# A change to a kernel

A Trainium2 kernel in raw Bass. Each change is traced through the code before it is run; then its result is given, and at the end why.

## The inputs

From the reference program:

~~~python
D_MODEL = 1024
BATCH = 1
SEQ = 256
DEPTH = 1
DEC_BATCH = 1
DEC_SEQ = 1024
PAST_LEN = 512
GRID_W = 64
HEAD_DIM = 64
N_Q_HEADS = 8
N_KV_HEADS = 2
Q_GROUP = N_Q_HEADS // N_KV_HEADS
ATTN_Q_W = N_Q_HEADS * HEAD_DIM
ATTN_KV_W = N_KV_HEADS * HEAD_DIM
Q_BLOCK = 128
ROPE_THETA = 10000.0
DN_HEADS = 8
DN_DK = 64
DN_DV = 64
DN_QK_W = DN_HEADS * DN_DK
DN_V_W = DN_HEADS * DN_DV
DN_CONV = 5
DN_CHUNK = 64
D_FF = -(-8 * D_MODEL // (3 * 256)) * 256
EPS = 1e-6
IN_WIDTHS = (ATTN_Q_W, ATTN_KV_W, ATTN_KV_W, DN_QK_W, DN_QK_W, DN_V_W, DN_V_W,
             2 * DN_HEADS, 2 * DN_HEADS, D_MODEL, D_MODEL)
IN_W = sum(IN_WIDTHS)
kernel_name = 'hybrid_gqa_gdn_prefix_diffusion_step'
_drawn_inputs = setup_inputs
def setup_inputs(seed: int = 0) -> dict:
    key = jax.random.key(seed)
    ks = jax.random.split(key, 32)
    nrm = lambda k, shape, s: jax.random.normal(k, shape, jnp.float32) * s
    dt = jax.random.uniform(ks[13], (DEPTH, 2, DN_HEADS), jnp.float32, 0.001, 0.1)
    return {
        'x_prompt': nrm(ks[0], (BATCH, SEQ, D_MODEL), 1.0),
        'x_sample': nrm(ks[1], (DEC_BATCH, DEC_SEQ, D_MODEL), 1.0),
        'cache_k': nrm(ks[2], (DEC_BATCH, DEPTH, PAST_LEN, N_KV_HEADS, HEAD_DIM), 1.0),
        'cache_v': nrm(ks[3], (DEC_BATCH, DEPTH, PAST_LEN, N_KV_HEADS, HEAD_DIM), 1.0),
        'state_fwd': nrm(ks[4], (DEC_BATCH, DEPTH, DN_HEADS, DN_DK, DN_DV), 0.1),
        'state_bwd': nrm(ks[5], (DEC_BATCH, DEPTH, DN_HEADS, DN_DK, DN_DV), 0.1),
        'c': nrm(ks[6], (DEC_BATCH, D_MODEL), 1.0),
        'c_ctx': nrm(ks[7], (D_MODEL,), 1.0),
        'w_ada': nrm(ks[8], (DEPTH, D_MODEL, 6 * D_MODEL), 0.5 * D_MODEL ** -0.5),
        'b_ada': nrm(ks[9], (DEPTH, 6 * D_MODEL), 0.02),
        'norm1_g': 1.0 + nrm(ks[10], (DEPTH, D_MODEL), 0.1),
        'w_in': nrm(ks[11], (DEPTH, D_MODEL, IN_W), D_MODEL ** -0.5),
        'q_norm_g': 1.0 + nrm(ks[12], (DEPTH, HEAD_DIM), 0.1),
        'k_norm_g': 1.0 + nrm(ks[14], (DEPTH, HEAD_DIM), 0.1),
        'conv_w': nrm(ks[15], (DEPTH, DN_CONV, 2 * DN_QK_W + DN_V_W), DN_CONV ** -0.5),
        'a_log': jnp.log(jax.random.uniform(ks[16], (DEPTH, 2, DN_HEADS), jnp.float32, 1.0, 16.0)),
        'dt_bias': jnp.log(jnp.expm1(dt)),
        'dn_norm_g': 1.0 + nrm(ks[17], (DEPTH, DN_DV), 0.1),
        'w_pa': nrm(ks[18], (DEPTH, ATTN_Q_W, D_MODEL), ATTN_Q_W ** -0.5),
        'w_pb': nrm(ks[19], (DEPTH, DN_V_W, D_MODEL), DN_V_W ** -0.5),
        'w_o': nrm(ks[20], (DEPTH, D_MODEL, D_MODEL), D_MODEL ** -0.5),
        'norm2_g': 1.0 + nrm(ks[21], (DEPTH, D_MODEL), 0.1),
        'w_gate': nrm(ks[22], (DEPTH, D_MODEL, D_FF), D_MODEL ** -0.5),
        'w_up': nrm(ks[23], (DEPTH, D_MODEL, D_FF), D_MODEL ** -0.5),
        'w_down': nrm(ks[24], (DEPTH, D_FF, D_MODEL), D_FF ** -0.5),
    }
def setup_inputs(seed=0):
    import zlib
    import numpy as np
    out = dict(_drawn_inputs(seed))
    spreads = {}
    factors = {'cache_k': 8.0,
     'cache_v': 8.0,
     'state_fwd': 8.0,
     'state_bwd': 28.817,
     'q_norm_g': 8.0,
     'dn_norm_g': 5.401}
    for name, (base, spread) in spreads.items():
        noise = np.random.default_rng([zlib.crc32(name.encode()), seed]).standard_normal(out[name].shape)
        drawn = base * np.exp(spread * noise) if base else spread * noise
        out[name] = jnp.asarray(drawn.astype(out[name].dtype))
    for name, factor in factors.items():
        out[name] = (out[name] * factor).astype(out[name].dtype)
    return out
~~~

## The kernel

This version passes the check below. Parts that the changes do not touch are left out, as marked.

~~~python
from contextlib import ExitStack
import numpy as np
import concourse.bass as bass
from concourse import mybir
F32 = mybir.dt.float32
F32R = mybir.dt.float32r
I32 = mybir.dt.int32
ACT = mybir.ActivationFunctionType
ALU = mybir.AluOpType
AX_X = mybir.AxisListType.X
P = 128
D = 1024
KT = D // P
CTX, LAT = 256, 1024
T = CTX + LAT
NT = T // P
GN = 320
# ... lines 18 to 30 left out
PADDED = T + 8
HT = T // 2
# ... lines 33 to 41 left out
def ada_and_norm(nc, io, keep, h_hi, h_lo):
    with ExitStack() as ctx:
        sb = lambda n, s, d=F32: ctx.enter_context(nc.sbuf_tensor(n, s, d))
        sem = lambda n: ctx.enter_context(nc.semaphore(n))
# ... lines 46 to 61 left out
        x_in = [sem(f"x_in{i}") for i in range(NT)]
# ... lines 63 to 234 left out
def split_product(nc, out, w_hi, w_lo, a_hi, a_lo, ks, first=True, last=True):
    for n, k in enumerate(ks):
        for q, (w, a) in enumerate(((w_hi, a_hi), (w_hi, a_lo), (w_lo, a_hi))):
            ins = nc.tensor.matmul(out, w(k), a(k), start=(first and n == 0 and q == 0), stop=(last and n == len(ks) - 1 and q == 2))
    return ins
def in_projection(nc, io, keep, tab, h_hi, h_lo):
    with ExitStack() as ctx:
        sb = lambda n, s, d=F32: ctx.enter_context(nc.sbuf_tensor(n, s, d))
        sem = lambda n: ctx.enter_context(nc.semaphore(n))
        ROWS, DR0 = NT * NH, CONV_TILES + 1
        raw, whi, wlo = keep["w_raw"], keep["w_hi"], keep["w_lo"]
# ... lines 246 to 263 left out
        ps = [ctx.enter_context(nc.psum_tensor(f"proj_ps{i}", [P, 512], F32)) for i in range(8)]
# ... lines 265 to 271 left out
        w_in = keep["w_in_sems"]
        stored = [sem("stored0"), sem("stored1")]
# ... lines 274 to 280 left out
        rows_done, squared, summed, rooted, inverse, rows_scaled, v_rows, cols_done, cols_out = (
            sem(n) for n in ("rows_done", "squared", "summed", "rooted", "inverse", "rows_scaled", "v_rows", "cols_done", "cols_out"))
# ... lines 283 to 348 left out
        def evacuate(copy, g, t, p, conv, done):
            pieces = segments(g * GN, (g + 1) * GN) if conv else [(g * GN, (g + 1) * GN, 0)]
            src = ps[4 * p + g] if conv else ps[g]
# ... lines 352 to 367 left out
        def _(act):
            cp = lambda o, s: nc.scalar.activation(o, s, ACT.Copy)
            def split_hi(t, p, arrivals, wait=True):
# ... lines 371 to 457 left out
        def _(dve):
# ... lines 459 to 494 left out
            def split_lo(t, p, wait=True):
# ... lines 496 to 499 left out
            def conv(i, first):
                for p in range(2):
# ... lines 502 to 515 left out
                    for c in range(CONV):
                        src = padded[:, p, c:c + PADDED - 4]
# ... lines 518 to 532 left out
            def scaled(j):
# ... lines 534 to 567 left out
        def _(pe):
# ... lines 569 to 624 left out
            def cols(j, n):
# ... lines 626 to 629 left out
                for m in range(4):
                    src = qn(j)[:, m * P:(m + 1) * P] if n == 0 else tile[:, j % 2, m * P:(m + 1) * P]
# ... lines 632 to 658 left out
def delta_scan(nc, io, keep, tab, h_hi, h_lo):
    with ExitStack() as ctx:
        sb = lambda n, s, d=F32: ctx.enter_context(nc.sbuf_tensor(n, s, d))
        sem = lambda n: ctx.enter_context(nc.semaphore("d_" + n))
# ... lines 663 to 669 left out
        XB = sb("x_base", [P, 2, NH, P], F32R)
# ... lines 671 to 674 left out
        XX = sb("x_inv", [P, 2, 2, H4, P], F32R)
# ... lines 676 to 684 left out
        A = [ctx.enter_context(nc.psum_tensor(f"bank_A{e}", [P, 512], F32)) for e in range(2)]
# ... lines 686 to 701 left out
        LV = list(range(4, LEVELS))
# ... lines 703 to 709 left out
        half = lambda h: slice(64 * (h % 2), 64 * (h % 2) + 64)
# ... lines 711 to 755 left out
        def _(sp):
            def load_kq(u):
                src = io["delta_t"][tile(u)][:, 1024:2048].rearrange("p (t n) -> p t n", t=2)
                sp.dma_start(kq[:, u % 4], src).then_inc(kq_in[u % 4], 16)
            def load_kv(u):
                src = io["delta_t"][tile(u)][:, 0:1024].rearrange("p (t n) -> p t n", t=2)
                sp.dma_start(kv[:, u % 2], src).then_inc(kv_in[u % 2], 16)
            def load_rows(u):
                for c in range(2):
                    if has(u - 2):
                        sp.wait_ge(e["a_out"], a_index["k", u - 2, c, 1] + 1)
                    src = io["g_rows"][u % 2, tile(u), 4 * c:4 * c + 4].rearrange("h n -> (h n)").partition_broadcast(P)
# ... lines 768 to 787 left out
            def store(u):
                sp.wait_ge(e["o_ready"], u + 1)
                sp.dma_start(io["o_rows"][u % 2, tile(u)], ost[:, u % 2]).then_inc(o_stored[u % 2], 16)
# ... lines 791 to 870 left out
        def _(pool):
# ... lines 872 to 891 left out
            def body(u):
                if has(u - 1):
                    decayed(u - 1)
                if has(u + 1):
                    k = u + 1
                    for c in range(2):
                        pool.wait_ge(e["a_out"], a_index["k", k, c, 1] + 1)
                        if has(u - 1):
                            pool.wait_ge(e["a_ps"], a_index["y", u - 1, LV[-1], c] + 1)
                        nc.gpsimd.tensor_tensor(NI[:, k % 2, c], NTf[:, k % 4, c], idn(keep["ident"][:]), ALU.add).then_inc(e["ni_ready"], 1)
                if has(u + 3):
                    k = u + 3
                    for c in range(2):
                        pool.wait_ge(e["exp_ready"], 2 * k + c + 1)
                        nc.gpsimd.tensor_tensor(DT[:, k % 2, c], DT[:, k % 2, c], idn(keep["tri"][:, k % 2]), ALU.mult).then_inc(e["di_ready"], 1)
                    for c in range(2):
                        pool.wait_ge(e["di_ready"], 2 * k + c + 1)
                        if has(u - 1):
                            pool.wait_ge(e["a_ps"], a_index["r", u - 1, c] + 1)
                        nc.gpsimd.tensor_tensor(NTf[:, k % 4, c], DT[:, k % 2, c], idn(keep["offdiag"][:]), ALU.mult).then_inc(e["ds_ready"], 1)
                        pool.wait_ge(e["ds_ready"], 2 * k + c + 1)
                        nc.gpsimd.tensor_tensor(NTf[:, k % 4, c], NTf[:, k % 4, c], col(k, NEGB_AT + 4 * c, 4).unsqueeze(2).to_broadcast([P, H4, P]), ALU.mult).then_inc(e["nb_ready"], 1)
# ... lines 914 to 916 left out
        def _(act):
            def split_hi(t):
# ... lines 919 to 946 left out
            def body(u):
                for i, lv in enumerate(LV):
                    fill(u, 3 * i)
                    for c in range(2):
                        if has(u):
                            act.wait_ge(e["z_ps"], z_index[u, lv, c] + 1)
                            nc.scalar.activation(XX[:, c].rearrange("p t h i -> p t (h i)"), BC[c][:], ACT.Copy).then_inc(e["x_ready"], 1)
                        fill(u, 3 * i + 1 + c)
                    if has(u + 1) and lv == LV[1]:
                        inverse_pair(u + 1)
                    if has(u + 3) and lv in (LV[1], LV[2]):
                        decay(u + 3, lv - LV[1])
                for s in range(3 * len(LV), SLOTS):
                    fill(u, s)
# ... lines 961 to 963 left out
        def _(dve):
            def split_lo(t):
# ... lines 966 to 997 left out
            def products(k, c):
                dve.wait_ge(e["nb_ready"], 2 * k + c + 1)
                n, d = NTf[:, k % 4, c], DT[:, k % 2, c]
                for odd in range(2):
                    a = a_index["k", k, c, odd]
                    ps = A[a % 2][:].rearrange("p (h t i) -> p h t i", h=2, t=2)
# ... lines 1004 to 1033 left out
            def body(u):
                for i, lv in enumerate(LV):
                    if has(u):
                        for c in range(2):
                            a = a_index["y", u, lv, c]
                            dve.wait_ge(e["a_ps"], a + 1)
                            nc.vector.tensor_tensor(Y[:, c], bank(a), idn(keep["levels"][:, lv - LV[0], u % 2]), ALU.mult).then_inc(e["a_out"], 1)
                    if has(u - 1):
                        recur(u - 1, REC_AT[lv])
                    if has(u + 1) and i < 2:
                        diagonal(u + 1, BASE_ROWS[2 * i])
                        diagonal(u + 1, BASE_ROWS[2 * i + 1])
                    fill(u, 3 * i)
                    for c in range(2):
                        if has(u + 2) and (lv, c) in K_AT:
                            products(u + 2, K_AT[lv, c])
                        fill(u, 3 * i + 1 + c)
                for c in range(2):
                    if has(u):
                        a = a_index["r", u, c]
                        dve.wait_ge(e["a_ps"], a + 1)
                        nc.vector.tensor_tensor(Y[:, c], bank(a), idn(keep["ident"][:]), ALU.add).then_inc(e["a_out"], 1)
                    if has(u - 1) and c == 0:
                        recur(u - 1, 3)
                    fill(u, 3 * len(LV) + c)
                for c in range(2):
                    if has(u):
                        dve.wait_ge(e["xr_ps"], 2 * u + c + 1)
                        nc.vector.tensor_tensor(WT[:, c], bankB(c), XX[:, c, 1].bitcast(F32), ALU.add).then_inc(e["w_ready"], 1)
                    if has(u - 1) and c == 0:
                        recur(u - 1, 4)
                    fill(u, 3 * len(LV) + 2 + c)
# ... lines 1066 to 1072 left out
        def _(pe):
# ... lines 1074 to 1079 left out
            def fill(u, s):
                for t, g, lo, hi in pieces[u, s]:
# ... lines 1082 to 1088 left out
                    for i in range(lo, hi):
                        k, part = divmod(i, 3)
# ... lines 1091 to 1095 left out
            def recur(u, c):
                if c in (0, 2):
                    operand, done = ((kT, "ks_ps"), None, (qT, "qs_ps"))[c]
# ... lines 1099 to 1135 left out
            def body(u):
                for i, lv in enumerate(LV):
                    src = (lambda x, c, m: XB[:, x, 4 * c + m]) if lv == LV[0] else (lambda x, c, m: XX[:, c, x, m])
# ... lines 1139 to 1197 left out
def gate_and_keys(nc, io, keep, K2, Vs, Qh, Ql):
    with ExitStack() as ctx:
        sb = lambda n, s, d=F32: ctx.enter_context(nc.sbuf_tensor(n, s, d))
        sem = lambda n: ctx.enter_context(nc.semaphore(n))
# ... lines 1202 to 1217 left out
        of = sb("o_fwd", [P, NT, 512])
# ... lines 1219 to 1224 left out
        z_in, z_act, added, squared, summed, small, scaled, o_turned, gated = (
            sem(n) for n in ("z_in", "z_act", "o_added", "o_squared", "o_summed", "o_small", "o_scaled", "o_turned", "o_gated_s"))
        o_in = [sem(f"o_in{j}") for j in range(5)]
# ... lines 1228 to 1329 left out
        def _(act):
            cp = lambda o, s: nc.scalar.activation(o, s, ACT.Copy)
# ... lines 1332 to 1374 left out
        def _(dve):
# ... lines 1376 to 1420 left out
            dve.wait_ge(summed, NT)
# ... lines 1422 to 1425 left out
            for g in range(2):
                for j0 in range(0, KTILES, 4):
# ... lines 1428 to 1430 left out
                    nc.vector.tensor_tensor(low, t_ps[n % 2][64:128, 0:w], low.bitcast(F32), ALU.subtract).then_inc(k_lo, 1)
                    n += 1
            for c in range(2):
                dve.wait_ge(q_hi, c + 1)
                nc.vector.tensor_tensor(flat(Ql[:, 0, 4 * c:4 * c + 4]), q_ps(1 + c), flat(Qh[:, 0, 4 * c:4 * c + 4]).bitcast(F32), ALU.subtract).then_inc(q_lo, 1)
# ... lines 1436 to 1438 left out
def attend(nc, io, keep, w, K2, Vs, Qh, Ql):
    with ExitStack() as ctx:
        sb = lambda n, s, d=F32: ctx.enter_context(nc.sbuf_tensor("t_" + n, s, d))
# ... lines 1442 to 1449 stand in the diff
        for t, _, _ in UNITS:
            base.append(base[-1] + per_unit(t))
        NP_ = base[-1]
        first_of = [base[4 * t] for t in range(len(TILES))]
# ... lines 1454 to 1477 left out
        names = ("gain_in q_in q_rows q_raw q_squared q_mean q_root q_step dup_done q_hi q_lo scores_done block_maxed neg_max "
                 "exp_done t_done hi_ready lo_ready pv_done inv_ready diag_ready wide_ps wide_ready low_ready sum_ready out_ready").split()
        e = {n: sem(n) for n in names}
        stored = [sem(f"stored{n}") for n in range(2)]
        block = ctx.enter_context(nc.Block())
        flat = lambda a: a.rearrange("p h d -> p (h d)")
        QS = [6 if r else 2 for _, _, _, r in TILES]
# ... lines 1485 to 1499 stand in the diff
        def block_of(x):
            u = unit_of[x]
            k = x - base[u]
            return u, k // 3, k % 3
        def freed_by(x):
            u, _, b = block_of(x)
            return base[u] + 2 * b + 2 if TILES[UNITS[u][0]][3] else base[u] + 1
# ... lines 1507 to 1510 left out
        def exps_slice(u, a, j):
            if TILES[UNITS[u][0]][3]:
                x = base[u] + 3 * a + j // 4
                return pf[:, x % SLOTS, (j % 4) * P:(j % 4) * P + P]
            return pf[:, base[u] % SLOTS, a * CTX + j * P:a * CTX + j * P + P]
        @block.sync
        def _(sp):
            sp.dma_start(qg[:], io["q_gain"]).then_inc(e["gain_in"], 16)
            def load(t):
                row, _, _, rotary = TILES[t]
                if t > 1:
                    sp.wait_ge(e["q_rows"], t - 1)
                sp.dma_start(qin[:], io["proj_t"][0:4, :, row * P:(row + 1) * P].rearrange("m p n -> p m n")).then_inc(e["q_in"], 16)
                if rotary:
                    if t > 1:
                        sp.wait_ge(e["q_step"], steps_to(t))
                    sp.dma_start(rt[:], io["rope_tiles"][row - 2:row - 1].rearrange("o p a d -> p (o a) d")).then_inc(e["q_in"], 16)
            def store(t):
# ... lines 1529 to 1553 stand in the diff
            def m_bank(freed, count):
                if m_last:
                    pe.wait_ge(*m_last.pop())
                m_last.append((freed, count))
# ... lines 1558 to 1569 left out
            def scores(x):
                u, a, b = block_of(x)
                t, g, pr = UNITS[u]
                _, key0, _, rotary = TILES[t]
# ... lines 1574 to 1610 left out
            def body(p):
                if p + LEAD < NP_:
                    scores(p + LEAD)
                if 0 <= p < NP_:
                    turn(p)
                if 0 <= p - LAG < NP_:
                    values(p - LAG)
                for u in units_at(p - 1, inv_at):
                    wide(u)
                for t in prep_at(p, 1):
                    rows(t)
                for t in prep_at(p, 14):
                    twice(t, 0)
                for t in prep_at(p, 16):
                    twice(t, 1)
            positions(body)
        @block.scalar
        def _(act):
            cp = lambda o, s: nc.scalar.activation(o, s, ACT.Copy)
# ... lines 1630 to 1643 left out
            def exps(x):
                u, a, b = block_of(x)
                rotary = TILES[UNITS[u][0]][3]
                act.wait_ge(e["neg_max"], sum(2 if TILES[UNITS[v][0]][3] else 1 for v in range(u)) + a + 1)
# ... lines 1648 to 1655 left out
            def exps_hi(p):
# ... lines 1657 to 1659 left out
                cp(ph[:, p % HL], t_ps[p % 2][:]).then_inc(e["hi_ready"], 1)
            def output_low(u):
# ... lines 1662 to 1664 left out
                cp(flat(tmp[:]), o_ps[64:128, 0:256]).then_inc(e["low_ready"], 1)
            def body(p):
                if 0 <= p + EARLY < NP_:
                    exps(p + EARLY)
                if 0 <= p < NP_:
                    exps_hi(p)
                for u in units_at(p, done_at):
                    output_low(u)
                for t in prep_at(p, 1):
                    raw(t)
                for t in prep_at(p, 4):
                    root(t)
                for t in prep_at(p, 14):
# ... lines 1678 to 1686 stand in the diff
            positions(body)
        @block.gpsimd
        def _(pool):
            over_heads = lambda a: a.unsqueeze(1).to_broadcast([P, NH, HD])
# ... lines 1691 to 1696 left out
            def queries(t):
                rotary, n = TILES[t][3], steps_to(t)
                pick = lambda a, at: a.rearrange("p h (x i) -> p h x i", x=2)[:, :, :, at:at + 16]
                sin = lambda part: rt[:, 1].rearrange("p (x i) -> p x i", x=2)[:, :, 16 * part:16 * part + 16].unsqueeze(1).to_broadcast([P, NH, 2, 16])
# ... lines 1701 to 1712 left out
                for part in range(2):
                    nc.gpsimd.tensor_tensor(pick(qt[:], 16 * part), pick(q1[:], 16 - 16 * part), sin(part), ALU.mult).then_inc(e["q_step"], 1)
# ... lines 1715 to 1721 left out
            def output(u):
# ... lines 1723 to 1725 left out
                if t >= 2:
                    pool.wait_ge(stored[t % 2], 16 * (t // 2))
                nc.gpsimd.tensor_tensor(oT[:, t % 2, 2 * g + pr], u_[:, u % 2], invb[:, u % 2], ALU.mult).then_inc(e["out_ready"], 1)
            def body(p):
                for u in units_at(p, inv_at):
                    diagonal(u)
                for u in units_at(p, done_at):
                    output(u)
                for t in prep_at(p, 2):
# ... lines 1735 to 1743 stand in the diff
            positions(body)
        @block.vector
        def _(dve):
            def mean(t):
# ... lines 1748 to 1751 left out
            def queries_lo(t, c):
                dve.wait_ge(e["q_hi"], 2 * t + c - 1)
                nc.vector.tensor_tensor(flat(Ql[:, t % 3, 4 * c:4 * c + 4]), m_ps[:], flat(Qh[:, t % 3, 4 * c:4 * c + 4]).bitcast(F32), ALU.subtract).then_inc(e["q_lo"], 1)
            def maximum(x):
                u, a, b = block_of(x)
                dve.wait_ge(e["scores_done"], x + 1)
                if TILES[UNITS[u][0]][3]:
# ... lines 1759 to 1766 left out
            def exps_lo(p):
# ... lines 1768 to 1770 left out
                nc.vector.tensor_tensor(pl[:, p % HL], t_ps[p % 2][:], ph[:, p % HL].bitcast(F32), ALU.subtract).then_inc(e["lo_ready"], 1)
# ... lines 1772 to 1793 left out
            def body(p):
                if p + LEAD < NP_:
                    maximum(p + LEAD)
                if 0 <= p < NP_:
                    exps_lo(p)
                for u in units_at(p, done_at):
                    output_sum(u)
                for u in units_at(p, inv_at):
                    inverse(u)
                for u in units_at(p - 1, inv_at):
                    widened(u)
                for t in prep_at(p, 3):
                    mean(t)
                for t in prep_at(p, 14):
                    queries_lo(t, 0)
                for t in prep_at(p, 16):
                    queries_lo(t, 1)
            positions(body)
def attention(nc, io, keep, w, weights, merge):
    with ExitStack() as ctx:
# ... lines 1814 to 1820 left out
        w["o_hi"], w["o_lo"] = sb(merge, "o_hi", [P, KT, HT], F32R), sb(merge, "o_lo", [P, KT, HT], F32R)
        w["x1a"] = sb(merge, "x1_first", [P, KT, HT])
        attend(nc, io, keep, w, K2, Vs, Qh, Ql)
HJ = HT // P
def half_segments(half, lo, hi):
    return [(a - half * HT, b - half * HT, s) for a, b, s in segments(half * HT + lo, half * HT + hi)]
def mix_out(nc, io, keep, w, x1, h_hi, h_lo):
    with ExitStack() as ctx:
        tag = "m_"
        sb = lambda n, s, d=F32: ctx.enter_context(nc.sbuf_tensor(tag + n, s, d))
        sem = lambda n: ctx.enter_context(nc.semaphore(tag + n))
        raw, whi, wlo = w["raw"], w["hi"], w["lo"]
        ring = sb("o_and_norm", [P, 4, HT])
        o_hi, o_lo, x1a = w["o_hi"], w["o_lo"], w["x1a"]
        m_hi = sb("merged_hi", [P, KT, HT], F32R)
        m_lo = sb("merged_lo", [P, KT, HT], F32R)
# ... lines 1837 to 1848 stand in the diff
        x1s = (x1a, x1)
        mod, mod_s = keep["mod"], keep["mod_scale"]
        cp = lambda o, s: nc.scalar.activation(o, s, ACT.Copy)
        groups = lambda p, a: ps[p][:, a:a + 2, 0:GN]
        two = lambda a: a.rearrange("p (g n) -> p g n", g=2)
        tok = lambda s: slice(s * HT, (s + 1) * HT)
# ... lines 1855 to 1870 stand in the diff
                    sp.wait_ge(e["m_lo"], n - 1)
                sp.dma_start(gate[:, n % 2, 0], io["proj_t"][10 + t, :, tok(s)]).then_inc(g_in[n % 2], 16)
                sp.dma_start(gate[:, n % 2, 1], io["proj_t"][18 + t, :, tok(s)]).then_inc(g_in[n % 2], 16)
            for n in range(2):
                load_gates(n)
            for u in range(2, NU):
                s, t = u // N, u % N
                sp.wait_ge(e["lo"], u - 1)
                sp.dma_start(raw[:, u % 2], io["w_mix"][t]).then_inc(w_in[u % 2], 16)
                if t < KT and t >= 2:
# ... lines 1881 to 1891 stand in the diff
                    sp.wait_ge(e["x1_ready"], t + 1)
                    sp.dma_start(io["x1_t"][t], x1a[:, t]).then_inc(e["x_out"], 16)
            for p in range(2):
                sp.wait_ge(e["lo"], NU - 1 + p)
                sp.dma_start(raw[:, p], io["w_up"][p]).then_inc(w["up_in"][p], 16)
            sp.wait_ge(e["x_out"], 16 * KT)
        @block.gpsimd
        def _(pool):
            for n in range(2 * KT):
                pool.wait_ge(e["weighted"], 2 * n + 2)
                nc.gpsimd.tensor_tensor(gate[:, n % 2, 0], gate[:, n % 2, 0], gate[:, n % 2, 1], ALU.add).then_inc(e["summed"], 1)
                pool.wait_ge(e["m_hi"], n + 1)
                nc.gpsimd.tensor_tensor(m_lo[:, n % KT], gate[:, n % 2, 0], m_hi[:, n % KT].bitcast(F32), ALU.subtract).then_inc(e["m_lo"], 1)
        @block.scalar
        def _(act):
            def split_hi(u):
                act.wait_ge(w_in[u % 2], 16 * (u // 2 + 1))
                if u >= 2:
# ... lines 1910 to 1918 stand in the diff
                if m >= 2:
                    act.wait_ge(e["sq_summed"], m - 1)
                nc.scalar.activation(sq[:, m % 2], x1a[:, m], ACT.Square).then_inc(e["x1_sq"], 1)
            def root():
                act.wait_ge(e["norm"], 1)
                nc.scalar.activation(rstd[:, 1], rstd[:, 0], ACT.Sqrt).then_inc(e["norm"], 1)
            def shifted(m):
                act.wait_ge(e["scaled"], m + 1)
# ... lines 1927 to 1932 stand in the diff
                    split_hi(u + 1)
                elif u:
                    act.wait_ge(w["up_in"][0], 16)
                    act.wait_ge(e["done"], NU - 1)
                    cp(whi[:, 0], raw[:, 0]).then_inc(w["up_hi"], 1)
                if t < KT:
                    n = s * KT + t
                    act.wait_ge(g_in[n % 2], 32 * (n // 2 + 1))
                    nc.scalar.activation(gate[:, n % 2], gate[:, n % 2], ACT.Sigmoid).then_inc(e["sig"], 1)
                    act.wait_ge(e["summed"], n + 1)
                    cp(m_hi[:, t], gate[:, n % 2, 0]).then_inc(e["m_hi"], 1)
                elif s == 0:
# ... lines 1945 to 1954 left out
        def _(dve):
            def split_lo(u):
                dve.wait_ge(e["hi"], u + 1)
                if u >= 2:
# ... lines 1959 to 1967 stand in the diff
                nc.vector.tensor_scalar(two(rstd[:, 0]), groups(1, 2), 1.0 / D, EPS, ALU.mult, ALU.add).then_inc(e["norm"], 1)
            def inverse():
                dve.wait_ge(e["norm"], 2)
                nc.vector.reciprocal(rstd[:, 0], rstd[:, 1]).then_inc(e["norm"], 1)
                dve.wait_ge(e["norm"], 3)
            def scaled(m):
                if m >= 2:
                    dve.wait_ge(e["h_lo"], m - 1)
                for lo, hi, seg in half_segments(0, 0, HT):
                    last = nc.vector.scalar_tensor_tensor(xs[:, m % 2, lo:hi], x1a[:, m, lo:hi], mod_s[:, 1, m, seg:seg + 1], rstd[:, 0, lo:hi], ALU.mult, ALU.mult)
                last.then_inc(e["scaled"], 1)
            def low(m):
                dve.wait_ge(e["h_hi"], m + 1)
# ... lines 1981 to 1986 stand in the diff
                    split_lo(u + 1)
                elif u:
                    dve.wait_ge(w["up_hi"], 1)
                    dve.wait_ge(e["done"], NU - 1)
                    nc.vector.tensor_tensor(wlo[:, 0], raw[:, 0], whi[:, 0].bitcast(F32), ALU.subtract).then_inc(w["up_lo"], 1)
                if s == 0 and t >= KT:
                    split_o(t)
                if NORM0 + 4 <= u < NORM0 + 4 + KT:
                    scaled(u - NORM0 - 4)
                dve.wait_ge(e["done"], u + 1)
                if t < KT:
                    n = s * KT + t
                    dve.wait_ge(e["sig"], n + 1)
                    for b in range(2):
# ... lines 2001 to 2008 stand in the diff
                    last.then_inc(e["x1_ready"], 1)
                if u == NORM0:
                    mean()
# ... lines 2012 to 2016 left out
        def _(pe):
            part = lambda a, g: lambda k: a[:, k, g * GN:(g + 1) * GN]
            of = lambda a, p: lambda k: a[:, p, k]
            def sum_of_squares(m):
                pe.wait_ge(e["x1_sq"], m + 1)
                for g in range(2):
                    last = nc.tensor.matmul(ps[1][:, 2 + g, 0:GN], keep["ones"][:], sq[:, m % 2, g * GN:(g + 1) * GN], start=(m == 0), stop=(m == KT - 1))
                last.then_inc(e["sq_summed"], 1)
            for u in range(NU):
                s, t, p = u // N, u % N, u % 2
                pe.wait_ge(e["lo"], u + 1)
                if u >= 2:
                    v = u - 2
                    if v % N < KT:
                        pe.wait_ge(e["weighted"], 2 * gated(v) + 2)
# ... lines 2032 to 2049 stand in the diff
                if u == NORM0:
                    sum_of_squares(KT - 2)
                    sum_of_squares(KT - 1)
def feed_forward(nc, io, keep, w, x1, h_hi, h_lo):
    with ExitStack() as ctx:
        sb = lambda n, s, d=F32: ctx.enter_context(nc.sbuf_tensor("f_" + n, s, d))
        sem = lambda n: ctx.enter_context(nc.semaphore("f_" + n))
        raw, whi, wlo = w["raw"], w["hi"], w["lo"]
        f_hi = sb("ff_hi", [P, FT, HT], F32R)
        f_lo = sb("ff_lo", [P, FT, HT], F32R)
        sg = sb("silu_gate", [P, 2, HT])
        hf = sb("ff_f32", [P, 2, HT])
        xs, rstd = sg[:, 0], sg[:, 1]
        ps = [ctx.enter_context(nc.psum_tensor(f"f_ps{p}", [P, 4, 512], F32)) for p in range(2)]
        names = "hi lo done sig prod f_hi f_lo y_t".split()
        E = [{n: w["up_" + n] if half == 0 and n in ("hi", "lo") else sem(f"{n}{half}") for n in names} for half in range(2)]
        W_IN = [w["up_in"], [sem(f"w_in{p}") for p in range(2)]]
        STORED = [[sem(f"stored{half}{p}") for p in range(2)] for half in range(2)]
        x1_in = [sem(f"x1_in{p}") for p in range(2)]
        x1_sq, sq_summed, norm, scaled, h_hi_new, h_lo_new = (sem(n) for n in "x1_sq sq_summed norm scaled h_hi h_lo".split())
# ... lines 2070 to 2074 left out
        cp = lambda o, s: nc.scalar.activation(o, s, ACT.Copy)
# ... lines 2076 to 2089 left out
        def _(sp):
# ... lines 2091 to 2114 left out
            def store(half, m):
                sp.wait_ge(E[half]["y_t"], m + 1)
                sp.dma_start(io["y_t"][m, :, half * HT:(half + 1) * HT], hf[:, m % 2]).then_inc(STORED[half][m % 2], 16)
# ... lines 2118 to 2146 left out
        def _(act):
            def split_hi(half, t, slot, arrivals, nk=KT, wait=True):
# ... lines 2149 to 2197 left out
        def _(dve):
            def split_lo(half, t, slot, nk=KT, wait=True):
# ... lines 2200 to 2204 left out
                nc.vector.tensor_tensor(wlo[:, slot, 0:nk], raw[:, slot, 0:nk], whi[:, slot, 0:nk].bitcast(F32), ALU.subtract).then_inc(E[half]["lo"], 1)
# ... lines 2206 to 2238 left out
            def down(half, m):
# ... lines 2240 to 2254 left out
                for g in range(2):
                    for lo, hi, seg in half_segments(half, g * GN, (g + 1) * GN):
                        src = hf[:, q, lo:hi] if half == 0 else x1[:, m, lo:hi]
# ... lines 2258 to 2264 left out
        def _(pe):
            part = lambda a, g: lambda k: a[:, k, g * GN:(g + 1) * GN]
            of = lambda a, p, k0=0: lambda k: a[:, p, k - k0]
# ... lines 2268 to 2287 left out
            def down(half, m):
# ... lines 2289 to 2291 left out
                for c, (a, b) in enumerate(PARTS):
# ... lines 2293 to 2301 left out
                    ins.then_inc(e["done"], 1)
# ... lines 2303 to 2306 left out
def merge_and_ffn(nc, io, keep, w, merge):
    with ExitStack() as ctx:
# ... lines 2309 to 2311 left out
        x1 = sb("x1_second", [P, KT, HT])
        h_hi, h_lo = sb("h2_hi", [P, KT, HT], F32R), sb("h2_lo", [P, KT, HT], F32R)
        mix_out(nc, io, keep, w, x1, h_hi, h_lo)
        merge.close()
        feed_forward(nc, io, keep, w, x1, h_hi, h_lo)
def build(nc, io):
    with ExitStack() as ctx:
        sb = lambda n, s, d=F32: ctx.enter_context(nc.sbuf_tensor(n, s, d))
        keep = {
            "ident": sb("ident_sb", [P, P]),
            "mod": sb("mod", [P, 48, 2]),
            "mod_scale": sb("mod_scale", [P, 2, KT, 2]),
            "bg": sb("beta_gate_cols", [P, NT, 32]),
            "ones": sb("ones_sb", [P, P]),
        }
# ... lines 2327 to 2333 stand in the diff
            tab = c0.enter_context(nc.sbuf_tensor("scalar_table", [P, 2, NT, SCW], F32))
            h_hi = [c0.enter_context(nc.sbuf_tensor("h_hi0", [P, KT, HT], F32R))]
            h_lo = [c0.enter_context(nc.sbuf_tensor("h_lo0", [P, KT, HT], F32R))]
            keep["w_raw"] = c0.enter_context(nc.sbuf_tensor("w_raw", [P, 2, KT, P], F32))
            keep["w_hi"] = c0.enter_context(nc.sbuf_tensor("w_hi", [P, 2, KT, P], F32R))
            keep["w_lo"] = c0.enter_context(nc.sbuf_tensor("w_lo", [P, 2, KT, P], F32R))
            with ExitStack() as c1:
                h_hi.append(c1.enter_context(nc.sbuf_tensor("h_hi1", [P, KT, HT], F32R)))
                h_lo.append(c1.enter_context(nc.sbuf_tensor("h_lo1", [P, KT, HT], F32R)))
# ... lines 2343 to 2345 left out
                ada_and_norm(nc, io, keep, h_hi, h_lo)
                in_projection(nc, io, keep, tab, h_hi, h_lo)
            with ExitStack() as c2:
# ... lines 2349 to 2351 left out
                delta_scan(nc, io, keep, tab, h_hi[0], h_lo[0])
        with ExitStack() as merge, ExitStack() as weights:
# ... lines 2354 to 2395 left out
        "w_in": tiles_of(w[:, cols]),
# ... lines 2397 to 2417 left out
    io = {n: nc.dram_tensor(f"{n}_dram", a.shape, mybir.dt.from_np(a.dtype), kind="ExternalInput").ap() for n, a in data.items()}
    for n, shape in SCRATCH.items():
        io[n] = nc.dram_tensor(n, shape, F32, kind="Internal").ap()
    for n, shape in RESULTS.items():
        io[n] = nc.dram_tensor(f"{n}_out", shape, F32, kind="ExternalOutput").ap()
# ... lines 2423 to 2428 left out
~~~

## The check

Each version is built for the chip and then run in the instruction-level simulator with its race detector on. The run must end, and the outputs must be finite and agree with the reference within bounds. A version can fail by a data race, a semaphore race, a deadlock, NaN or inf, wrong values, a read of memory that it has not written, or a refusal by the build. The simulator fills memory that was never written with NaN and refuses most reads of bytes that still belong to an earlier tile.

## Change 1, to the kernel above

~~~diff
--- before.py
+++ after.py
@@ -1442,8 +1442,7 @@
         sem = lambda n: ctx.enter_context(nc.semaphore("t_" + n))
         LEAD, EARLY, LAG = 7, 4, 2
         SBANKS, SLOTS, HL, UR = 4, 12, 3, 8
-        LATENT = [(2 + i, CTX, 3, True) for i in range(LAT // P)]
-        TILES = LATENT[:3] + [(i, 0, 1, False) for i in range(CTX // P)] + LATENT[3:]
+        TILES = [(2 + i, CTX, 3, True) for i in range(LAT // P)] + [(i, 0, 1, False) for i in range(CTX // P)]
         UNITS = [(t, g, pr) for t in range(len(TILES)) for g in range(2) for pr in range(2)]
         per_unit = lambda t: 2 * TILES[t][2] if TILES[t][3] else 1
         base = [0]
@@ -1485,15 +1484,16 @@
         steps_to = lambda t: sum(QS[1:t])
         loads_to = lambda t: sum(32 if r else 16 for _, _, _, r in TILES[1:t])
         PREP = {t: first_of[t - 1] - LEAD for t in range(1, len(TILES))}
-        for t in range(3, 6):
-            PREP[t] = PREP[2] + 12 * (t - 2)
+        PREP[len(TILES) - 1] = PREP[len(TILES) - 2] + 10
         prep_at = lambda p, offset: [t for t in range(1, len(TILES)) if PREP[t] + offset == p]
         inv_at = lambda u: base[u] + 2 if per_unit(UNITS[u][0]) > 1 else base[u] - 1
         units_at = lambda p, at: [u for u in range(len(UNITS)) if at(u) == p]
         done_at = lambda u: base[u + 1] - 1 + LAG
-        MERGE_AT = done_at(4 * 4 + 3) + 2
-        o_split_at = lambda p: [k for k in range(KT) if MERGE_AT + 30 + 6 * k == p]
-        w_split_at = lambda p: [k for k in range(2) if MERGE_AT + 84 + 8 * k == p]
+        MERGE_TILE = 5
+        EARLY_K = (4, 5, 6, 7, 0, 1, 2, 3)
+        early = lambda a, n: a[:, EARLY_K[n], (0 if n < 4 else CTX):HT]
+        o_split_at = lambda p: [n for n in range(KT) if first_of[MERGE_TILE] + 12 + 8 * n == p]
+        w_split_at = lambda p: [k for k in range(2) if first_of[MERGE_TILE] + 82 + 8 * k == p]
         def positions(body):
             for p in range(-LEAD, NP_ + LAG + 3):
                 body(p)
@@ -1529,25 +1529,27 @@
                 row = TILES[t][0]
                 sp.wait_ge(e["out_ready"], 4 * t + 4)
                 sp.dma_start(io["oa_t"][:, :, row * P:(row + 1) * P].rearrange("m p n -> p m n"), oT[:, t % 2]).then_inc(stored[t % 2], 16)
-            def body(p):
-                for t in range(1, len(TILES)):
-                    if max(PREP[t] - 4, -LEAD) == p:
-                        load(t)
-                for t in range(len(TILES)):
-                    if done_at(4 * t + 3) == p:
-                        store(t)
-                if p == MERGE_AT:
+            for t in range(1, len(TILES)):
+                load(t)
+                if t >= 2:
+                    store(t - 2)
+                if t == MERGE_TILE:
                     for n in keep["od_out"]:
                         sp.wait_ge(n, 16 * (NT // 5))
                     for n in range(2):
-                        sp.wait_ge(stored[n], 16 * len([t for t in range(5) if t % 2 == n]))
-                    for k in range(KT):
-                        sp.dma_start(w["x1a"][:, k], (io["oa_t"][k] if k < 4 else io["od_t"][k - 4])[:, 0:HT]).then_inc(w["o_in"][k // 4], 16)
+                        sp.wait_ge(stored[n], 16 * len([v for v in range(3) if v % 2 == n]))
+                    for k in range(4):
+                        sp.dma_start(w["x1a"][:, 4 + k], io["od_t"][k][:, 0:HT]).then_inc(w["early_in"], 16)
+                    for k in range(4):
+                        sp.dma_start(w["x1a"][:, k, CTX:HT], io["oa_t"][k][:, CTX:HT]).then_inc(w["early_in"], 16)
                     for k in range(2):
                         sp.dma_start(w["raw"][:, k], io["w_mix"][k]).then_inc(w["w_in"][k], 16)
-            positions(body)
+            store(len(TILES) - 2)
+            store(len(TILES) - 1)
             for n in range(2):
                 sp.wait_ge(stored[n], 16 * (len(TILES) // 2))
+            for k in range(4):
+                sp.dma_start(w["x1a"][:, k, 0:CTX], io["oa_t"][k][:, 0:CTX]).then_inc(w["o_in"], 16)
         @block.tensor
         def _(pe):
             m_last = []
@@ -1678,9 +1680,9 @@
                     queries_hi(t, 0)
                 for t in prep_at(p, 16):
                     queries_hi(t, 1)
-                for k in o_split_at(p):
-                    act.wait_ge(w["o_in"][k // 4], 64)
-                    cp(w["o_hi"][:, k], w["x1a"][:, k]).then_inc(w["o_split"], 1)
+                for n in o_split_at(p):
+                    act.wait_ge(w["early_in"], 128)
+                    cp(early(w["o_hi"], n), early(w["x1a"], n)).then_inc(w["early_hi"], 1)
                 for k in w_split_at(p):
                     act.wait_ge(w["w_in"][k], 16)
                     cp(w["hi"][:, k], w["raw"][:, k]).then_inc(w["split_hi"], 1)
@@ -1735,9 +1737,9 @@
                     squares(t)
                 for t in prep_at(p, 5):
                     queries(t)
-                for k in o_split_at(p):
-                    pool.wait_ge(w["o_split"], k + 1)
-                    nc.gpsimd.tensor_tensor(w["o_lo"][:, k], w["x1a"][:, k], w["o_hi"][:, k].bitcast(F32), ALU.subtract).then_inc(w["o_split_lo"], 1)
+                for n in o_split_at(p):
+                    pool.wait_ge(w["early_hi"], n + 1)
+                    nc.gpsimd.tensor_tensor(early(w["o_lo"], n), early(w["x1a"], n), early(w["o_hi"], n).bitcast(F32), ALU.subtract).then_inc(w["early_lo"], 1)
                 for k in w_split_at(p):
                     pool.wait_ge(w["split_hi"], k + 1)
                     nc.gpsimd.tensor_tensor(w["lo"][:, k], w["raw"][:, k], w["hi"][:, k].bitcast(F32), ALU.subtract).then_inc(w["split_lo"], 1)
@@ -1837,12 +1839,13 @@
         gate = sb("gates", [P, 2, 2, HT])
         sq, rstd, xs = ring[:, 2:4], ring[:, 2:4], ring[:, 0:2]
         ps = [ctx.enter_context(nc.psum_tensor(f"{tag}ps{p}", [P, 4, 512], F32)) for p in range(2)]
+        w_in = w["w_in"]
         g_in = [sem(f"g_in{p}") for p in range(2)]
-        w_in, o_in = w["w_in"], w["o_in"] + [sem(f"o_late{p}") for p in range(2)]
+        o_in = [sem(f"o_late{p}") for p in range(2)]
         x_in = [sem(f"x_in{s}") for s in range(2)]
-        names = "x_out done sig weighted summed m_hi m_lo x1_ready x1_sq sq_summed norm scaled h_hi h_lo".split()
+        names = "x_out o_split o_split_lo done sig weighted summed m_hi m_lo x1_ready x1_sq sq_summed norm scaled h_hi h_lo".split()
         e = {n: sem(n) for n in names}
-        e["hi"], e["lo"], e["o_split"], e["o_split_lo"] = w["split_hi"], w["split_lo"], w["o_split"], w["o_split_lo"]
+        e["hi"], e["lo"] = w["split_hi"], w["split_lo"]
         block = ctx.enter_context(nc.Block())
         N = 2 * KT
         NU = 2 * N
@@ -1855,16 +1858,20 @@
         gated = lambda u: u // N * KT + min(u % N, KT)
         mixed = lambda u: u // N * KT + max(u % N - KT, 0)
         NORM0 = N
-        o_raw = lambda n: x1a[:, n] if n < KT else ring[:, n % 2]
-        o_sem = lambda n: (o_in[n // 4], 64) if n < KT else (o_in[2 + n % 2], 16 * ((n - KT) // 2) + 16)
+        o_raw = lambda n: ring[:, n % 2]
+        splits_to = lambda n: 4 + n - KT
         @block.sync
         def _(sp):
             def load_o(n):
                 s, k = n // KT, n % KT
                 src = io["oa_t"][k] if k < 4 else io["od_t"][k - 4]
                 if n >= KT + 2:
-                    sp.wait_ge(e["o_split_lo"], n - 1)
-                sp.dma_start(o_raw(n), src[:, tok(s)]).then_inc(o_sem(n)[0], 16)
+                    sp.wait_ge(e["o_split_lo"], splits_to(n - 1))
+                sp.dma_start(o_raw(n), src[:, tok(s)]).then_inc(o_in[n % 2], 16)
+            def load_x(half, k):
+                if half == 0:
+                    sp.wait_ge(e["o_split_lo"], 4)
+                sp.dma_start(x1s[half][:, k], io["x_t"][k, :, tok(half)]).then_inc(x_in[half], 16)
             def load_gates(n):
                 s, t = n // KT, n % KT
                 if n >= 2:
@@ -1881,11 +1888,10 @@
                     load_gates(s * KT + t)
                 if s == 0 and KT + 2 <= t < KT + 4:
                     load_gates(t - 2)
-                if s == 0 and t in (4, KT + 4):
-                    half = t // KT
-                    if half == 0:
-                        sp.wait_ge(e["o_split_lo"], KT)
-                    sp.dma_start(x1s[half][:], io["x_t"][:, :, tok(half)].rearrange("m p n -> p m n")).then_inc(x_in[half], 16)
+                if s == 0 and 3 <= t < 3 + KT:
+                    load_x(0, t - 3)
+                if u >= KT + 4 and u < 2 * KT + 4:
+                    load_x(1, u - KT - 4)
                 if s == 0 and t >= KT:
                     load_o(t)
                 if s == 1 and t < KT:
@@ -1910,9 +1916,8 @@
                     act.wait_ge(e["done"], u - 1)
                 cp(whi[:, u % 2], raw[:, u % 2]).then_inc(e["hi"], 1)
             def split_o(n):
-                act.wait_ge(*o_sem(n))
-                if n >= KT:
-                    act.wait_ge(e["done"], KT)
+                act.wait_ge(o_in[n % 2], 16 * ((n - KT) // 2) + 16)
+                act.wait_ge(e["done"], KT)
                 cp(o_hi[:, n % KT], o_raw(n)).then_inc(e["o_split"], 1)
             def squares(m):
                 act.wait_ge(e["x1_ready"], m + 1)
@@ -1927,6 +1932,9 @@
                 for lo, hi, seg in half_segments(0, 0, HT):
                     last = nc.scalar.activation(h_hi[:, m, lo:hi], xs[:, m % 2, lo:hi], ACT.Identity, bias=mod[:, 24 + m, seg:seg + 1])
                 last.then_inc(e["h_hi"], 1)
+            act.wait_ge(w["o_in"], 64)
+            for k in range(4):
+                cp(o_hi[:, k, 0:CTX], x1a[:, k, 0:CTX]).then_inc(e["o_split"], 1)
             for u in range(NU):
                 s, t = u // N, u % N
                 if 2 <= u + 1 < NU:
@@ -1959,9 +1967,8 @@
                     dve.wait_ge(e["done"], u - 1)
                 nc.vector.tensor_tensor(wlo[:, u % 2], raw[:, u % 2], whi[:, u % 2].bitcast(F32), ALU.subtract).then_inc(e["lo"], 1)
             def split_o(n):
-                dve.wait_ge(e["o_split"], n + 1)
-                if n >= KT:
-                    dve.wait_ge(e["done"], KT)
+                dve.wait_ge(e["o_split"], splits_to(n + 1))
+                dve.wait_ge(e["done"], KT)
                 nc.vector.tensor_tensor(o_lo[:, n % KT], o_raw(n), o_hi[:, n % KT].bitcast(F32), ALU.subtract).then_inc(e["o_split_lo"], 1)
             def mean():
                 dve.wait_ge(e["sq_summed"], KT)
@@ -1981,6 +1988,9 @@
                 for lo, hi, seg in half_segments(0, 0, HT):
                     last = nc.vector.scalar_tensor_tensor(h_lo[:, m, lo:hi], xs[:, m % 2, lo:hi], mod[:, 24 + m, seg:seg + 1], h_hi[:, m, lo:hi].bitcast(F32), ALU.add, ALU.subtract)
                 last.then_inc(e["h_lo"], 1)
+            for k in range(4):
+                dve.wait_ge(e["o_split"], k + 1)
+                nc.vector.tensor_tensor(o_lo[:, k, 0:CTX], x1a[:, k, 0:CTX], o_hi[:, k, 0:CTX].bitcast(F32), ALU.subtract).then_inc(e["o_split_lo"], 1)
             for u in range(NU):
                 s, t = u // N, u % N
                 if 2 <= u + 1 < NU:
@@ -2001,8 +2011,7 @@
                         nc.vector.tensor_tensor(two(gate[:, n % 2, b]), groups(u % 2, 2 * b), two(gate[:, n % 2, b]), ALU.mult).then_inc(e["weighted"], 1)
                 else:
                     m = t - KT
-                    if m == 0:
-                        dve.wait_ge(x_in[s], 16)
+                    dve.wait_ge(x_in[s], 16 * (m + 1))
                     for g in range(2):
                         for lo, hi, seg in half_segments(s, g * GN, (g + 1) * GN):
                             last = nc.vector.scalar_tensor_tensor(x1s[s][:, m, lo:hi], ps[u % 2][:, g, lo - g * GN:hi - g * GN], mod[:, 16 + m, seg:seg + 1], x1s[s][:, m, lo:hi], ALU.mult, ALU.add)
@@ -2032,18 +2041,23 @@
                     else:
                         pe.wait_ge(e["x1_ready"], mixed(v) + 1)
                 if t < KT:
-                    for b in range(2):
+                    for b in (range(2) if u else (1, 0)):
                         if u == NORM0 + 1 and b == 1:
                             pe.wait_ge(e["norm"], 1)
-                        if t == 0:
-                            pe.wait_ge(e["o_split_lo"], s * KT + 4 * b + 4)
+                        if u == 0 and b == 1:
+                            pe.wait_ge(w["early_lo"], KT)
+                        elif t == 0:
+                            pe.wait_ge(e["o_split_lo"], s * KT + 4 * b + 4 - 4 * s)
                         for g in range(2):
                             last = split_product(nc, ps[p][:, 2 * b + g, 0:GN], of(whi, p), of(wlo, p), part(o_hi, g), part(o_lo, g), range(4 * b, 4 * b + 4))
                 else:
                     if t == KT:
+                        pe.wait_ge(e["m_lo"], s * KT + KT - 1)
+                        for g in range(2):
+                            split_product(nc, ps[p][:, g, 0:GN], of(whi, p), of(wlo, p), part(m_hi, g), part(m_lo, g), range(KT - 1), last=False)
                         pe.wait_ge(e["m_lo"], s * KT + KT)
                     for g in range(2):
-                        last = split_product(nc, ps[p][:, g, 0:GN], of(whi, p), of(wlo, p), part(m_hi, g), part(m_lo, g), range(KT))
+                        last = split_product(nc, ps[p][:, g, 0:GN], of(whi, p), of(wlo, p), part(m_hi, g), part(m_lo, g), range(KT - 1 if t == KT else 0, KT), first=(t > KT))
                 last.then_inc(e["done"], 1)
                 if s == 0 and t >= KT + 2:
                     sum_of_squares(t - KT - 2)
@@ -2327,7 +2341,7 @@
         keep["w_in_sems"] = [ctx.enter_context(nc.semaphore(f"w_in{p}")) for p in range(2)]
         keep["od_out"] = [ctx.enter_context(nc.semaphore(f"od_out{j}")) for j in range(5)]
         one = lambda n: ctx.enter_context(nc.semaphore("m_" + n))
-        keep["merge"] = {n: one(n) for n in ("split_hi", "split_lo", "o_split", "o_split_lo")} | {n: [one(f"{n}{p}") for p in range(2)] for n in ("w_in", "o_in")}
+        keep["merge"] = {n: one(n) for n in ("split_hi", "split_lo", "early_in", "early_hi", "early_lo", "o_in")} | {"w_in": [one(f"w_in{p}") for p in range(2)]}
         keep["first_sem"] = ctx.enter_context(nc.semaphore("first_sem"))
         with ExitStack() as c0:
             keep["tri"] = c0.enter_context(nc.sbuf_tensor("tri_sb", [P, 2, P], F32))
~~~

### Trace

1. Hunks in order.
 - `TILES` becomes eight latent tiles, then two context tiles.
 - `PREP` of the last tile, `o_split_at` and `w_split_at` are changed; `MERGE_TILE`, `EARLY_K` and `early` are new.
 - The sync body of `attend` becomes a plain load/store loop. Merge loads move to t == 5 on `early_in`, and four late loads go on `o_in`.
 - ScalarE and GpSimd splits go through `early` with `early_hi` and `early_lo`.
 - `mix_out` gets its own `o_split` and `o_split_lo` semaphores, and its `o_in` is now only the `o_late` pair; `o_raw` is the ring only; `splits_to` is added.
 - `load_x` replaces one DMA per half by eight, all on `x_in[half]`.
 - `split_o` waits are recounted, and ScalarE and VectorE prologues split `[:, k, 0:CTX]`.
 - VectorE waits `x_in[s]` at `16 * (m + 1)`.
 - TensorE does u = 0 with b = 1 first, and t == KT in two parts.
 - `keep["merge"]` gets the new names.

2. Do the early loads read finished rows? `x1a[:, k, CTX:HT]` needs tokens 256 to 639, which are row tiles 2, 3, 4, now t = 0, 1, 2. The waits are `stored[0]` at 32 and `stored[1]` at 16. `store(3)` was issued just before and also adds to `stored[1]`. However, `store(3)` needs `out_ready` at 16, and the pool's `output` for t = 3 first waits `stored[1]` at 16. Store 1 has therefore landed before store 3 exists, and the count 16 is unambiguous. `store(4)` comes later, so 32 on `stored[0]` is also clean.

3. Can the sync loop block a load needed by compute? A latent tile has 24 positions, so `first_of[t]` is 24t up to t = 8 (192), and tile 9 starts at 196. `load(9)` stands behind `store(6)`, whose output is at `done_at(27)` = 169. `PREP[9]` = 161 + 10 = 171, so its rows are wanted at 172. `load(5)` stands behind `store(2)` at 73 and is wanted at 90. The merge at t = 5 follows `store(3)` at 97; the first split is at 120 + 12 = 132. `load(6)` after it is wanted at 114. No cycle appears in these orders.

4. Does tile 9's preparation overlap tile 8's harmfully? Tile 8's `twice` calls stand at 175 and 177; tile 9's rows, squares, mean, root and queries at 172 to 176. Tile 9's second query half is at 187, before `scores(196)` at 189. For `queries(9)` at 176, a wait on tile 8's `twice(8, 1)` at 177 closes no cycle: `diagonal(29)` at 176 precedes it on the pool, and TensorE needs no later pool work by 177. The buffer waits of `squares`, `raw` and `queries` are in left-out lines, so nothing more is inferred.

5. Are the early splits complete? The `early_in` loads are 4 + 4, giving 128, and ScalarE waits 128, the sum of all. For n = 0..3, `EARLY_K` gives 4..7 over 0:640; for n = 4..7 it gives 0..3 over 256:640. The prologues write 0:256 of k = 0..3 after `o_in` 64, again the full sum. Every column of `o_hi` and `o_lo` has a writer. TensorE at u = 0 waits `early_lo` 8 for b = 1, then `o_split_lo` 4 for b = 0. Closed.

6. Do the second-half counts fit? `splits_to(8)` = 4. After split n the count is n - 3, equal to `splits_to(n + 1)`. `load_o(10)` waits `splits_to(9)` = 5, which is split 8, the previous user of ring slot 0. `load_o(15)` waits 10, which is split 13. At s = 1, t = 0, TensorE waits 8 + 4 - 4 = 8 and then 12; the final total is 12. These agree.

7. Does the split product at t == KT keep its accumulation flags? The first call covers k = 0..6 with start on its first matmul and `last=False`. The second covers k = 7 with `first=False`. Banks g = 0 and g = 1 differ, so leaving one group open while the other begins clears no bits of it. For t > KT, `first=True` and range(0, 8) restore the old form. The `m_lo` wait at KT - 1 counts seven of the half's eight tiles and covers k = 0..6.

8. Is `x1a` free when `load_x(0, 0)` overwrites it? Sync waits `o_split_lo` 4; by then VectorE has read the context columns, and ScalarE did so before it. The early readers belong to the previous block. The memory reuse is ordered.

9. Which increments can meet the new wait on `x_in`? Half 0 issues `load_x(0, t - 3)` at t = 3..10, each adding 16 to the same `x_in[0]`. The sync gate in that loop is `sp.wait_ge(e["lo"], u - 1)`: 2 at u = 3, 3 at u = 4, 9 at u = 10. These waits concern weight splits. `load_x` itself waits only for `o_split_lo` 4. No line between two of these DMAs waits on `x_in[0]`.

10. On VectorE, at u = 8 (m = 0), `split_lo(9)` has already raised `lo` to 10, and then `dve.wait_ge(x_in[s], 16 * (m + 1))` waits for 16. Sync may by then have passed u = 10, so all eight DMAs can have been issued and up to 128 can arrive. Is 16 proof that k = 0 landed? The Trainium skill, in its DMA page, states that a DMA's 16 is made of increments by up to 16 engines finishing independently, that completion is not FIFO per issuing engine, and that two DMAs in flight on one semaphore let a later one fill an earlier one's count. Counted on `x_in[0]` alone, ten increments from k = 0 and six from k = 1 would meet the wait while some of `x1a[:, 0]` is unwritten by the DMA.

11. A middle trip, m = 3, waits 64 where k = 4..7 add to the same semaphore: the same doubt. Only m = 7, at 128, is the full sum. Half 1 has the same counts on `x_in[1]`, with its loads issued at u = 12..19. Does another wait supply the order? VectorE's `done` at u + 1 follows weights and matmuls, which never read x. No other wait on `x_in` supplies it; whether the same-queue weight loads do stays open. The removed form was one DMA and one wait at 16, which had no such doubt. The other shared counts here, 64, 128, and 32 on `g_in`, are full sums of what may be in flight.

12. Weighing: the counts, columns and bank flags close. The likely fault is the intermediate wait on `x_in`, first met at u = 8. If same-queue DMAs are not taken as ordered, the same gap leaves VectorE's read of `x1a` unordered against its DMA, and the ambiguous count is the primary fault. The forecast is a semaphore race; values may well come out right on a friendly timing. The remaining doubt is whether the detector takes same-queue DMAs as ordered.

Verdict before the run: it fails with a semaphore race (chance of passing: 22 in 100).

### Result

The version deadlocked.

~~~text
DeadlockException: Deadlock detected!
simulate(): machine quiescent with 53 timeline(s) still parked — deadlock:
  core 0 I-20372: parked on SemWait { wait: SyncWait { sync_type: semaphore, id: 108, ant_name: Some("m_split_lo"), wait_mode: sem_ge_imm, wait_value: Some(2), wait_reg: None }, receive_overhead_ns: 0 }
  core 0 I-20534: parked on SemWait { wait: SyncWait { sync_type: semaphore, id: 157, ant_name: Some("m_weighted"), wait_mode: sem_ge_imm, wait_value: Some(4), wait_reg: None }, receive_overhead_ns: 35 }
  core 0 I-20610: parked on SemWait { wait: SyncWait { sync_type: semaphore, id: 156, ant_name: Some("m_summed"), wait_mode: sem_ge_imm, wait_value: Some(2), wait_reg: None }, receive_overhead_ns: 8 }
[cut]
~~~

## Trying a fix

The message, cut after three entries, shows "m_split_lo" short of 2, "m_weighted" of 4 and "m_summed" of 2. `NP_` is 8 * 24 + 2 * 4 = 200, so `positions` ends at 204. The new `w_split_at`, 120 + 82 + 8 * k, gives 202 and 210: the split of weight tile 1 is never emitted. `split_lo` stays at 1, TensorE never starts u = 1, and GpSimd and ScalarE wait for its gates (n = 1). Both splits must fall inside the range; 72 gives 192 and 200, after the last early split at 188. Steps 9 to 11 raised a separate doubt, which this run never reached: partial counts on `x_in[s]`. Waiting for the full 128 at m = 0 needs no new semaphores.

~~~diff
--- before.py
+++ after.py
@@ -1494,5 +1494,5 @@
         early = lambda a, n: a[:, EARLY_K[n], (0 if n < 4 else CTX):HT]
         o_split_at = lambda p: [n for n in range(KT) if first_of[MERGE_TILE] + 12 + 8 * n == p]
-        w_split_at = lambda p: [k for k in range(2) if first_of[MERGE_TILE] + 82 + 8 * k == p]
+        w_split_at = lambda p: [k for k in range(2) if first_of[MERGE_TILE] + 72 + 8 * k == p]
         def positions(body):
             for p in range(-LEAD, NP_ + LAG + 3):
@@ -2012,5 +2012,6 @@
                 else:
                     m = t - KT
-                    dve.wait_ge(x_in[s], 16 * (m + 1))
+                    if m == 0:
+                        dve.wait_ge(x_in[s], 16 * KT)
                     for g in range(2):
                         for lo, hi, seg in half_segments(s, g * GN, (g + 1) * GN):
~~~

Both weight splits are now emitted, so `split_lo` reaches 2 and u = 1 can start. The full `x_in` wait risks a new cycle: at u = 8 it needs sync to pass u = 10, where the load needs `lo` at 9 and `m_lo` at 7, both already raised; `load_o(10)` comes after it. Half 1 is loaded by u = 19 and wanted at u = 24. Remaining doubt lies in left-out lines and code the first run never reached. Chance of passing: 77 in 100.

The patched version passed the check.

The run confirms that slot 1's split position was the deadlock and that waiting for 128 at m = 0 closes no cycle; no chip ran it. The new offset cures the fault. The `x_in` hunk gives up the per-tile wait: VectorE's first residual add of a half needs all eight loads, though these stay separate DMAs.

## Why change 1 failed

The deciding rule is in the code: work keyed to a position that `positions` does not visit is not emitted, so its increments are missing from the program, and a chip would hang too. Before the change the keys hung on `MERGE_AT` = 83, and 83 + 84 + 8 * k gave 167 and 175, well inside a range that ends at 204.

The trace in hindsight. Step 1 named `w_split_at`, and no later step worked out its positions. Step 3 had the numbers needed (192 at tile 8, 196 at tile 9) and even computed 120 + 12, but never formed 120 + 90 or compared it with the end of `positions`. Step 5 checked the activation splits' coverage and counts but not the weight splits'; `2 <= u + 1` shows that `mix_out` relies on two earlier ones. Step 12's claim that the counts close is therefore false.

Steps 9 to 12 forecast a semaphore race on `x_in`. Step 12 was wrong to rank it as the fault met first: u = 8 is never reached, and step 10's claim that `lo` has risen to 10 is false for this version. Sync stops at u = 3, where `sp.wait_ge(e["lo"], u - 1)` asks for 2, so it does not pass u = 10 and no `load_x` is issued.

With both weight splits emitted and the old counts kept, the hazard on a chip does not stand. VectorE's wait on `x_in[s]` for tile m comes after it has followed, through `hi` and `w_in`, a weight load that sync issues after `load_x(s, m)`. Both loads use all 16 engines, and by the DMA page each engine's increment lands only after its earlier writes, so the doubt in step 12 about same-queue DMAs does excuse the old counts.

To carry over. When a change reorders units or moves work keyed by `== p`, compute the first and last keys of every such list and compare them with the first and last positions of the loop that emits it. Then count that the next block's starting semaphore values are reached.
